# A change to a kernel

A Trainium2 kernel in raw Bass. Each change is traced through the code before it is run; then its result is given, and at the end why.

## The inputs

From the reference program:

~~~python
D_MODEL = 1024
BATCH = 1
SEQ = 512
DEPTH = 2
EPS = 1e-6
NEG_INF = -1e30
FORCE = 1e4
HEAD_DIM = 64
D_MIX = D_MODEL
GDN_HEADS = D_MIX // 4 // HEAD_DIM
GDN_WIDTH = GDN_HEADS * HEAD_DIM
GDN_CONV = 4
GDN_CHUNK = 64
NSA_HEADS = D_MIX // 2 // HEAD_DIM
NSA_WIDTH = NSA_HEADS * HEAD_DIM
NSA_KV_HEADS = 2
NSA_GROUP = NSA_HEADS // NSA_KV_HEADS
NSA_KV_WIDTH = NSA_KV_HEADS * HEAD_DIM
CMP_STRIDE = 16
CMP_LEN = 2 * CMP_STRIDE
SLC_BLOCK = 64
N_SELECT = 16
WINDOW = 512
Q_BLOCK = 128
CONV_WIDTH = D_MIX - GDN_WIDTH - NSA_WIDTH
CONV_GROUPS = 4
CONV_K = 3
ROPE_THETA = 500000.0
ROT_DIM = HEAD_DIM // 4
D_FF = ((8 * D_MODEL + 3 * 256 - 1) // (3 * 256)) * 256
IN_SIZES = (GDN_WIDTH, GDN_WIDTH, GDN_WIDTH, GDN_WIDTH, GDN_HEADS, GDN_HEADS,
            NSA_WIDTH, NSA_KV_WIDTH, NSA_KV_WIDTH, NSA_KV_WIDTH, NSA_KV_WIDTH, NSA_KV_WIDTH, NSA_KV_WIDTH,
            3 * NSA_HEADS, CONV_WIDTH, CONV_WIDTH, CONV_WIDTH)
D_IN = sum(IN_SIZES)
def setup_inputs(seed: int = 0) -> dict:
    key = jax.random.key(seed)
    ks = jax.random.split(key, 20)
    f32 = jnp.float32
    nrm = lambda k, shp, sc: jax.random.normal(k, shp, f32) * sc
    gain = lambda k, shp: 1.0 + 0.02 * jax.random.normal(k, shp, f32)
    dt = jnp.exp(jax.random.uniform(ks[5], (DEPTH, GDN_HEADS), f32) * (jnp.log(0.1) - jnp.log(0.001)) + jnp.log(0.001))
    return {
        "x": nrm(ks[0], (BATCH, SEQ, D_MODEL), 1.0),
        "positions": jnp.tile(jnp.arange(SEQ, dtype=jnp.int32)[None, :], (BATCH, 1)),
        "attn_norm": gain(ks[1], (DEPTH, D_MODEL)),
        "w_in": nrm(ks[2], (DEPTH, D_MODEL, D_IN), D_MODEL ** -0.5),
        "gdn_conv_w": nrm(ks[3], (DEPTH, GDN_CONV, 3 * GDN_WIDTH), GDN_CONV ** -0.5),
        "gdn_a_log": jnp.log(jax.random.uniform(ks[4], (DEPTH, GDN_HEADS), f32, 1.0, 16.0)),
        "gdn_dt_bias": dt + jnp.log(-jnp.expm1(-dt)),
        "gdn_norm": gain(ks[6], (DEPTH, HEAD_DIM)),
        "nsa_q_norm": gain(ks[7], (DEPTH, HEAD_DIM)),
        "nsa_k_norm": gain(ks[8], (DEPTH, 3, HEAD_DIM)),
        "nsa_cmp_pe": nrm(ks[9], (DEPTH, 2, CMP_LEN, HEAD_DIM), 0.1),
        "nsa_cmp_w1": nrm(ks[10], (DEPTH, 2, CMP_LEN * HEAD_DIM, HEAD_DIM), (CMP_LEN * HEAD_DIM) ** -0.5),
        "nsa_cmp_w2": nrm(ks[11], (DEPTH, 2, HEAD_DIM, HEAD_DIM), HEAD_DIM ** -0.5),
        "conv_w": nrm(ks[12], (DEPTH, CONV_K, CONV_WIDTH), CONV_K ** -0.5),
        "w_out": nrm(ks[13], (DEPTH, D_MIX, D_MODEL), D_MIX ** -0.5),
        "ffn_norm": gain(ks[14], (DEPTH, D_MODEL)),
        "w_gate_up": nrm(ks[15], (DEPTH, D_MODEL, 2 * D_FF), D_MODEL ** -0.5),
        "w_down": nrm(ks[16], (DEPTH, D_FF, D_MODEL), D_FF ** -0.5),
    }
def setup_inputs(seed=0):
    import zlib
    import numpy as np
    out = dict(_drawn_inputs(seed))
    spreads = {}
    factors = {'gdn_norm': 6.793, 'nsa_q_norm': 8.0, 'nsa_k_norm': 8.0, 'ffn_norm': 2.808}
    for name, (base, spread) in spreads.items():
        noise = np.random.default_rng([zlib.crc32(name.encode()), seed]).standard_normal(out[name].shape)
        drawn = base * np.exp(spread * noise) if base else spread * noise
        out[name] = __import__('jax').numpy.asarray(drawn.astype(out[name].dtype))
    for name, factor in factors.items():
        out[name] = (out[name] * factor).astype(out[name].dtype)
    return out
~~~

## The kernel

This version passes the check below. Parts that the changes do not touch are left out, as marked.

~~~python
from collections import namedtuple
from contextlib import ExitStack
import numpy as np
import concourse.bass as bass
from concourse import mybir
F32 = mybir.dt.float32
F32R = mybir.dt.float32r
BF16 = mybir.dt.bfloat16
I32 = mybir.dt.int32
ALU = mybir.AluOpType
ACT = mybir.ActivationFunctionType
AX = mybir.AxisListType.X
P = 128
EPS = 1e-6
NEG = -1e30
HEAD = 64
CMP_STRIDE, CMP_LEN = 16, 32
ROPE_THETA = 500000.0
ROT = HEAD // 4
HALF = ROT // 2
SLOT = 288
N_PARAMS = 16
N_PLAIN = 3
N_TSLOTS = 5
T_ORDER = ("T1", "T2", "T4", "T3")
T_READY = (2, 3, 3, 4)
LAG_TRANSPOSE, LAG_PV = 3, 6
N_SLOTS = 24
CMP_SLOTS = (8, 9)
RECUR_SLOTS = (3, 6, 10, 12)
EVACUATE_FIRST = (3, 5, 14)
OG_SLOT = 13
OUT_SLOTS = (22, 23)
RSQRT_SEED = 1597463007.0
Params = namedtuple("Params", "an fn cw scw alog dtb gng qg kg pe_c w2c")
class Semaphores(dict):
    def __init__(self, nc, ctx):
        self.nc, self.ctx = nc, ctx
    def __missing__(self, name):
        self[name] = self.ctx.enter_context(self.nc.semaphore(name))
        return self[name]
    def at(self, name, value, layer):
        return self[name], layer * PER_LAYER.get(name, 0) + value
PER_LAYER = {
    "A": 4, "Dm": 32, "Lmask": 1, "PcT": 2, "TD": 128, "a_hi": 22, "a_lo": 22, "cadd": 4, "cexp": 1,
    "cfac": 1, "cmax": 1, "cmem": 1, "cmp": 3, "cmp_hid": 1, "cmp_kn": 1, "cmp_th": 1, "cmp_u": 1, "cmx": 1,
    "conv": 6, "conv_w": 96, "cprob": 2, "cpt": 2, "cpv": 4, "csc": 2, "cy": 6, "d_in": 64, "d_out": 16, "dabs": 4, "dexp": 4,
    "ev_act": 16, "ev_dve": 10, "exp": 64, "g": 1, "gT": 6, "gback": 6, "gcum": 1, "geg": 1, "geg2": 1, "gexp": 1,
    "gexp1": 1, "gln": 1, "gr": 4, "gram": 4, "gsq": 1, "gsum": 1, "gtm": 6, "gtr": 6, "gy": 1, "gsc": 41, "hhi": 16,
    "hlo": 16, "hop": 20, "hop_act": 8, "hop_dve": 16, "hps": 16, "inverse": 24, "kcT": 1, "kgain": 2, "khi": 2, "klo": 2, "kn": 1, "kps": 2, "kred": 2, "ksq": 2, "mix_hi": 4,
    "mix_lo": 4, "mixc_hi": 2, "mixc_lo": 2, "mixg_hi": 2, "mixg_lo": 2, "mm": 130, "ngth": 1, "nmax": 24, "nq2": 4,
    "norm_gains": 16, "ffn_gains": 16, "oS": 4, "roots": 2, "rootps": 2, "rstd": 2, "rb2": 1, "unscaled": 2, "og": 4, "ogT": 2, "ored": 1, "oroot": 1, "osq": 1, "pTa": 24, "pTd": 24,
    "params": 160, "pscaled": 48, "ptr": 48, "pv": 8, "qdec": 1, "qhi": 4, "qkmask": 1, "qkn": 1, "qlo": 4, "qn": 4,
    "qnT": 4, "qnps": 4, "qps": 4, "qred": 4, "qrms": 1, "qseed": 1, "qsq": 4, "roped": 1, "scan": 1, "score": 24,
# ... lines 55 to 61 stand in the diff
        self.engine, self.sem, self.n = engine, sem, 0
    def __call__(self, instruction):
        self.n += 1
        instruction.then_inc(self.sem, 1)
        self.engine.wait_ge(self.sem, self.n)
def trunk(nc, A, out):
    T, D = A["x"].shape[1:]
    DEPTH = A["w_in"].shape[0]
    DFF = A["w_down"].shape[1]
    NT, KD = T // P, D // P
    GH, NH, NG = D // 4 // HEAD, D // 2 // HEAD, 2
    GW, NW, KW = GH * HEAD, NH * HEAD, NG * HEAD
    NC = T // CMP_STRIDE - 1
    NW1 = NC + 2
    FT = DFF // P // 2
    assert (T, D, GH, NH) == (512, 1024, 4, 8) and FT * 2 * P == DFF
    o = np.cumsum([0, GW, GW, GW, GW, GH, GH, NW] + [KW] * 6 + [3 * NH, GW, GW, GW]).tolist()
    GQ, GK, GV, GZ, GB, GA, NQ, KC, VC, KS, VS, KWN, VWN, NGT, CB, CC, CX = o[:17]
    ZG = GA + GH - GZ
    CHUNKS = [("gq", GQ, 256, "C"), ("gk", GK, 256, "C"), ("gv", GV, 256, "C"), ("zg", GZ, ZG + 3 * NH, "T"),
              ("kv", KS, 512, "A"), ("kv", KS, 512, "B"),
              ("cmp", KC, 256, "C"), ("cc", CC, 256, "C"),
              ("nq", NQ, 512, "A"), ("nq", NQ, 512, "B"),
              ("cx", CX, 256, "C"), ("cb", CB, 256, "C")]
    N_IN = len(CHUNKS)
    N_OUT = 2 * (D // 512)
    OUT_KS = ((2, 3, 6, 7), (0, 1, 4, 5))
    OUT_BANKS = ((2, 3, 0, 1), (4, 5, 6, 7))
    DOWN = [(0, 4), (4, 4), (8, FT - 8)]
    PER_HALF = FT + 2 * len(DOWN)
    FFN0 = N_IN + N_OUT
    N_CHUNKS = FFN0 + 2 * PER_HALF
    def is_fast(cnt):
        return N_PLAIN <= cnt < 2 * FT
    def block_of(c):
        f, i = divmod(c - FFN0, PER_HALF)
        return f * FT + i if c >= FFN0 and i < FT else None
    def chunk_of(cnt):
        return FFN0 + cnt // FT * PER_HALF + cnt % FT
    def splits(c):
        return c + 1 + sum(is_fast(cnt) for cnt in map(block_of, range(FFN0, c + 1)) if cnt is not None)
# ... lines 103 to 118 left out
    def mm_through(n):
        return sum(PAIR_MM[GROUPS[m][1]] if paired(m) else 1 for m in range(n + 1))
    def tile_done(n, t):
        return mm_through(n) - (1 if t == 0 else 0)
    def banks_before(n):
        return sum(len(PAIR_TILES[GROUPS[m][1]]) if paired(m) else 1 for m in range(n))
# ... lines 125 to 135 left out
    with ExitStack() as ctx:
# ... lines 137 to 139 left out
        S = Semaphores(nc, ctx)
# ... lines 141 to 146 left out
        prm = [Params(sb(f"an{l}", [P, KD]), sb(f"fn{l}", [P, KD]), sb(f"cw{l}", [P, 6, 4]), sb(f"scw{l}", [P, 2, 3]),
# ... lines 148 to 163 left out
        hhi = sb("hT_hi", [P, KD, T], F32R)
# ... lines 165 to 167 left out
        hlo = sb("hT_lo", [P, KD, T], F32R)
# ... lines 169 to 187 left out
        ps = ctx.enter_context(nc.psum_tensor("ps", [P, 8, 512], F32))
        def at(off, *shape):
            v = arena[:, off:off + int(np.prod(shape))]
            if len(shape) == 2:
                return v.rearrange("p (a b) -> p a b", a=shape[0])
            if len(shape) == 3:
                return v.rearrange("p (a b c) -> p a b c", a=shape[0], b=shape[1])
            if len(shape) == 4:
                return v.rearrange("p (a b c d) -> p a b c d", a=shape[0], b=shape[1], c=shape[2])
            return v
        junk = pbuf[:, 1024:2048]
        rb = rbt[:]
        sums = at(20480, KD, T)
# ... lines 201 to 289 left out
        def input_hi(act, ks, l):
            for k in ks:
                act.wait_ge(*S.at("hps", k + 1, l))
                nc.scalar.activation(hhi[:, k, :], ps[:, 4 + k % 4, :], ACT.Copy, scale=prm[l].an[:, k:k + 1]
                                     ).then_inc(S["hhi"], 1)
        def input_lo(dve, ks, l):
            for k in ks:
                dve.wait_ge(*S.at("hhi", k + 1, l))
                nc.vector.scalar_tensor_tensor(out=hlo[:, k, :], in0=ps[:, 4 + k % 4, :], scalar=prm[l].an[:, k:k + 1],
                                               in1=hhi[:, k, :].bitcast(F32), op0=ALU.mult, op1=ALU.subtract
                                               ).then_inc(S["hlo"], 1)
        def input_block(t, k):
            return nc.tensor.transpose(ps[:, 4 + k % 4, t * P:(t + 1) * P], x[:, t, k * P:(k + 1) * P], ident[:])
        def load_gains(sp, l):
            p = prm[l]
            sp.dma_start(p.an[:], A["attn_norm"][l].rearrange("(k p) -> p k", p=P)).then_inc(S["norm_gains"], 16)
        def load_params(sp, l):
            p = prm[l]
            sp.dma_start(p.fn[:], A["ffn_norm"][l].rearrange("(k p) -> p k", p=P)).then_inc(S["ffn_gains"], 16)
# ... lines 309 to 407 left out
        def quarter(v, k0, h):
            return v[:, k0:k0 + 4, h * T // 2:(h + 1) * T // 2]
        def a_operand(name, b):
            if name in A_QUARTERS:
                return quarter((hhi, hlo)[b], *A_QUARTERS[name])
            return quarter((shi, slo)[b], *S_QUARTERS[name])
# ... lines 414 to 419 left out
        def loads(c):
            return sum(3 if N_IN <= i < FFN0 else 2 if i >= FFN0 and (i - FFN0) % PER_HALF < FT else 2 if i < N_IN and CHUNKS[i][0] == "zg" else 1
# ... lines 422 to 481 left out
        def sync_layer(sp, l):
            for c in range(2, N_CHUNKS):
# ... lines 484 to 487 left out
                if cnt is not None and is_fast(cnt):
                    sp.wait_ge(*S.at("sum", 1 + 4 * (cnt - N_PLAIN) + 4, l))
# ... lines 490 to 549 left out
        def tensor_layer(pe, l):
            def first_transposes():
                pe.wait_ge(S["consts"], 1)
                keep_warm(14)
                for t in range(NT):
                    pe.wait_ge(S[f"x_in{t}"], 16)
                    for k in range(4):
                        mm = input_block(t, k)
                        if t == NT - 1:
                            mm.then_inc(S["hps"], 1)
                    keep_warm(4 if t < NT - 1 else 12)
                first_transpose(4)
                first_transpose(5)
            def keep_warm(n):
                for _ in range(n):
                    nc.tensor.transpose(ps[:, 3, 0:P], ident[:], ident[:])
            def first_transpose(k):
                pe.wait_ge(*S.at("hlo", k - 3, l))
                for t in range(NT):
                    mm = input_block(t, k)
                mm.then_inc(S["hps"], 1)
            def tile_transposes(t, m):
                pe.wait_ge(*S.at("x_down", 12 + t + 1, m - 1))
                if t == 0:
                    pe.wait_ge(*S.at("hlo", 4, m))
                for k in range(4, KD):
                    mm = input_block(t, k)
                    if t == NT - 1:
                        mm.then_inc(S["hps"], 1)
            def root_rows():
                pe.wait_ge(*S.at("rstd", 1, l))
                for t in range(NT):
                    mm = nc.tensor.transpose(ps[:, 6, t * P:(t + 1) * P], st[:, 8, 8 + t:9 + t].broadcast_to([P, P]), ident[:])
                mm.then_inc(S["rootps"], 1)
            def raw_block(t, k):
                return nc.tensor.transpose(ps[:, k % 4, t * P:(t + 1) * P], x[:, t, k * P:(k + 1) * P], ident[:])
            def raw_first_half():
                pe.wait_ge(*S.at("x_res", NT, l))
                for k in range(KD // 2):
                    for t in range(NT):
                        mm = raw_block(t, k)
                    mm.then_inc(S["hps"], 1)
            def raw_tile(t):
# ... lines 593 to 598 stand in the diff
                        mm.then_inc(S["hps"], 1)
            def first_groups():
                w = CHUNKS[0][2]
                W, h = (slot(whi, 0, KD, w), slot(wlo, 0, KD, w)), (hhi, hlo)
                if l == 0:
                    pe.wait_ge(S["act_first"], NT + 1)
                    for k0 in (0, 2):
                        for ready, part in ((S["hhi"], 0), (S["hlo"], 1)):
                            for k in (k0, k0 + 1):
                                pe.wait_ge(ready, k + 1)
                                for g in range(2):
                                    nc.tensor.matmul(ps[:, in_bank(g), :], W[0][:, k, g * P:(g + 1) * P], h[part][:, k, :],
                                                     start=part == 0 and k == 0, stop=False)
                            if k0:
                                first_transpose(6 + part)
                pe.wait_ge(*S.at("w_hi", 1, l))
                for half in range(0 if l else 1, 2):
                    for g in range(2):
                        if half == 0 and l:
                            pe.wait_ge(*S.at("x_down", 12 + g + 1, l - 1))
                        for ready, part in ((S.at("hhi", 0, l), 0), (S.at("hlo", 0, l), 1)):
                            for k in range(4 * half, 4 * half + 4):
                                pe.wait_ge(ready[0], ready[1] + k + 1)
                                nc.tensor.matmul(ps[:, in_bank(g), :], W[0][:, k, g * P:(g + 1) * P], h[part][:, k, :],
                                                 start=part == 0 and k == 0, stop=False)
                        if half == 0 and g == 0 and l:
                            tile_transposes(NT - 1, l)
                pe.wait_ge(*S.at("w_lo", 1, l))
                for g in range(2):
                    three_pass(ps[:, in_bank(g), :], lambda b, k: W[b][:, k, g * P:(g + 1) * P], lambda b, k: h[b][:, k, :],
                               2, range(KD), False, True, S["mm"])
                    if g == 0:
                        root_rows()
            def three_pass(out_ap, a, b, part, kts, first, last, sem=None):
                ab, bb = ((0, 0), (0, 1), (1, 0))[part]
                for i, k in enumerate(kts):
                    mm = nc.tensor.matmul(out_ap, a(ab, k), b(bb, k), start=first and i == 0,
                                          stop=last and i == len(kts) - 1)
                if sem is not None:
                    mm.then_inc(sem, 1)
            def in_group(n, part):
# ... lines 640 to 653 left out
                h = (hhi, hlo)
# ... lines 655 to 667 left out
            def pair_part(n, t, half, part):
# ... lines 669 to 677 left out
                W, h = (slot(whi, c, KD // 2, 512), slot(wlo, c, KD // 2, 512)), (hhi, hlo)
# ... lines 679 to 697 left out
            def cmp_second():
                pe.wait_ge(*S.at("cmp_hid", 1, l))
                for k in range(2):
                    for g in range(NG):
                        rows = slice(k * HEAD, (k + 1) * HEAD)
                        mm = nc.tensor.matmul(ps[0:NC, (3, 7)[k], g * HEAD:(g + 1) * HEAD],
                                              hid[rows, 0, g * NC:(g + 1) * NC], prm[l].w2c[rows, :],
# ... lines 705 to 876 left out
            def scores(k):
# ... lines 878 to 892 left out
                for i in tiles_of(s):
                    n, c0 = max(256, (i + 1) * P), 256 if i == 1 else 0
                    for part in range(3):
                        for a in range(2):
                            rows = slice(a * HEAD, (a + 1) * HEAD)
                            nc.tensor.matmul(ps[:, b0 + a, c0:c0 + n],
                                             hhi[rows, (p, 4 + p, p)[part], i * P:(i + 1) * P],
                                             hlo[rows, (br, br, 2 + br)[part], 0:n],
# ... lines 901 to 1052 left out
            def ffn_first():
                pe.wait_ge(*S.at("w_lo", splits(FFN0), l))
                W = (slot(whi, FFN0, KD, 256), slot(wlo, FFN0, KD, 256))
                h = (hhi, hlo)
                pe.wait_ge(*S.at("hlo", KD + KD // 2, l))
# ... lines 1058 to 1063 left out
                pe.wait_ge(*S.at("hlo", KD + KD, l))
# ... lines 1065 to 1079 left out
                return mm
            def fast_block(cnt):
                c, j = chunk_of(cnt), cnt - N_PLAIN
                X, Y, Z = (fast_bank(cnt, name) for name in "XYZ")
                if cnt == N_PLAIN:
                    pe.wait_ge(*S.at("gsc", N_PLAIN - 1, l))
                elif cnt == FT:
                    pe.wait_ge(*S.at("x_down", 7, l))
                else:
                    pe.wait_ge(*S.at("gsc", halves_done(cnt - 1, 0), l))
                pe.wait_ge(*S.at("w_lo", splits(c) - 1, l))
                block_product(c, "A11", "B11", X, True, False).then_inc(S["prod"], 1)
                if cnt == N_PLAIN:
                    pe.wait_ge(*S.at("sum_lo", 4, l))
                if cnt == FT:
                    pe.wait_ge(*S.at("x_down", 8, l))
                else:
                    pe.wait_ge(*S.at("up_mul", halves_done(cnt - 1, 0), l))
                pe.wait_ge(*S.at("sum_lo", 4 + 4 * j + 1, l))
                block_product(c, "S1", "T1", Z, True, False).then_inc(S["prod"], 1)
                pe.wait_ge(*S.at("p_copy", 3 * j + 1, l))
                pe.wait_ge(*S.at("sum_lo", 4 + 4 * j + 2, l))
                block_product(c, "S2", "T2", Y, False, False).then_inc(S["prod"], 1)
                pe.wait_ge(*S.at("w_lo", splits(c), l))
                block_product(c, "A12", "B21", X, False, True).then_inc(S["prod"], 1)
                pe.wait_ge(*S.at("p_copy", 3 * j + 3, l))
                pe.wait_ge(*S.at("sum_lo", 4 + 4 * j + 4, l))
                block_product(c, "S3", "T3", Y, False, False).then_inc(S["prod"], 1)
                pe.wait_ge(*S.at("p_add", 2 * j + 1, l))
                block_product(c, "S4", "B22", Z, False, True).then_inc(S["mm"], 1)
                pe.wait_ge(*S.at("p_add", 2 * j + 2, l))
                block_product(c, "A22", "T4", Y, False, True).then_inc(S["mm"], 1)
            for f in range(2):
                for i in range(FT):
                    c, cnt = FFN0 + f * PER_HALF + i, f * FT + i
                    if cnt == 0:
                        ffn_first()
                        continue
                    if is_fast(cnt):
# ... lines 1119 to 1124 stand in the diff
                        if i >= 3:
                            pe.wait_ge(*S.at("up_mul" if s else "gsc", cnt - 1, l))
                        elif f == 1:
                            pe.wait_ge(*S.at("x_down", 4 + 2 * i + s + 1, l))
                        for part in range(3):
                            three_pass(ps[:, ffn_bank(cnt, s), :], lambda b, k: W[b][:, k, s * P:(s + 1) * P],
                                       lambda b, k: h[b][:, k, :], part, range(KD), part == 0, part == 2,
                                       S["mm"] if part == 2 else None)
                for ch in range(2):
                    for q, (k0, kn) in enumerate(DOWN):
                        c = FFN0 + f * PER_HALF + FT + ch * 3 + q
                        pe.wait_ge(*S.at("w_lo", splits(c), l))
                        if ch == 0:
                            pe.wait_ge(*S.at("a_lo", f * FT + k0 + kn, l))
                        W = (slot(whi, c, kn, 512), slot(wlo, c, kn, 512))
                        a = (ahi, alo)
                        for t in range(NT):
                            if q == 0 and f == 0 and ch == 0 and t == 0:
                                pe.wait_ge(*S.at("roots", 2, l))
                            if q == 0 and f == 1 and ch == 0:
                                pe.wait_ge(*S.at("x_down", t + 1, l))
                            for part in range(3):
                                three_pass(ps[:, (4 if ch == 0 else 0) + t, :],
                                           lambda b, k: a[b][:, k0 + k, t * P:(t + 1) * P], lambda b, k: W[b][:, k, :],
                                           part, range(kn), q == 0 and part == 0, q == 2 and part == 2,
                                           S["mm"] if part == 2 else None)
                            if l + 1 < DEPTH and f == 1 and ch == 1:
                                if q == 0 and t == 0:
                                    pe.wait_ge(*S.at("x_down", 12, l))
                                    for k in range(4):
                                        for u in range(NT):
                                            mm = input_block(u, k)
                                        mm.then_inc(S["hps"], 1)
                                if q == 2 and t:
                                    tile_transposes(t - 1, l + 1)
        def scalar_layer(act, l):
            def split_hi(c, l=l):
                if c >= N_CHUNKS:
                    c, l = c - N_CHUNKS, l + 1
# ... lines 1164 to 1173 left out
                nc.scalar.activation(whi[:, c % 2, 0:kt * w], raw[:, c % 2, 0:kt * w], ACT.Copy).then_inc(S["w_hi"], 1)
            def block_hi(c, part):
                act.wait_ge(*S.at(f"w_in{c % 2}", 16 * loads(c), l))
                act.wait_ge(*S.at("mm", mm_count(c - 2), l))
                dst, src = slot(whi, c, KD, 256), slot(raw, c, KD, 256)
                if part == 0:
                    nc.scalar.activation(dst[:, 0:4, 0:P], src[:, 0:4, 0:P], ACT.Copy).then_inc(S["w_hi"], 1)
                else:
                    nc.scalar.activation(dst[:, 4:8, :], src[:, 4:8, :], ACT.Copy).then_inc(S["w_hi"], 1)
            def t_hi(c, n):
                name = T_ORDER[n]
                act.wait_ge(*S.at("sum", 1 + 4 * (block_of(c) - N_PLAIN) + T_READY[n], l))
                nc.scalar.activation(w_operand(c, name, 0), t_bank(name), ACT.Copy).then_inc(S["sum_hi"], 1)
            def sum_hi(q):
                act.wait_ge(*S.at("sum", 1, l))
                k0, h = S_PARTS[q]
                nc.scalar.activation(quarter(shi, k0, h), quarter(sums, k0, h), ACT.Copy).then_inc(S["sum_hi"], 1)
            def copy_p1(cnt):
                act.wait_ge(*S.at("prod", 5 * (cnt - N_PLAIN) + 1, l))
                if cnt == N_PLAIN:
                    act.wait_ge(*S.at("up_mul", N_PLAIN - 1, l))
                elif cnt == FT:
                    act.wait_ge(*S.at("x_down", 8, l))
                nc.scalar.activation(fast_bank(cnt, "Y"), fast_bank(cnt, "X"), ACT.Copy).then_inc(S["p_copy"], 1)
            def copy_u2(cnt):
                act.wait_ge(*S.at("prod", 5 * (cnt - N_PLAIN) + 3, l))
                nc.scalar.activation(u2c, fast_bank(cnt, "Y"), ACT.Copy).then_inc(S["p_copy"], 1)
            def copy_p5(cnt):
                act.wait_ge(*S.at("prod", 5 * (cnt - N_PLAIN) + 2, l))
                nc.scalar.activation(p5c, fast_bank(cnt, "Z"), ACT.Copy).then_inc(S["p_copy"], 1)
            def gate_silu(cnt, h):
                act.wait_ge(*S.at("gsc", halves_done(cnt, h), l))
                v = token_half(ft[:, cnt % 2, :], h) if is_fast(cnt) else ft[:, cnt % 2, :]
                nc.scalar.activation(v, v, ACT.Silu).then_inc(S["silu"], 1)
            def block_a_hi(cnt):
                act.wait_ge(*S.at("up_mul", halves_done(cnt, 1), l))
                nc.scalar.activation(ahi[:, cnt % FT, :], ft[:, cnt % 2, :], ACT.Copy).then_inc(S["a_hi"], 1)
            def raw_hi(c):
                act.wait_ge(*S.at("ffn_gains", 16, l))
                for k in (2 * c, 2 * c + 1):
# ... lines 1214 to 1219 stand in the diff
                name = CHUNKS[GROUPS[n][0]][0]
                root = st[:, 8, 8 + t:9 + t]
                act.wait_ge(*S.at("mm", tile_done(n, t), l))
                b = ps[:, in_bank(n, t), :]
                if name == "kv":
                    i = ev(kv[:, t, :], b, root)
                else:
                    if t == 0:
                        act.wait_ge(*S.at("cmp", 1, l))
                    i = ev(nq[:, t, :].rearrange("p (m a d) -> p a m d", a=2, d=HEAD),
                           b.rearrange("p (a m d) -> p a m d", a=2, d=HEAD), root)
                i.then_inc(S["ev_act"], 1)
            def empty_group(n):
                c, g, _ = GROUPS[n]
                if paired(n):
                    for t in PAIR_TILES[g]:
                        empty_pair(n, t)
                    return
                name = CHUNKS[c][0]
                root = st[:, 8, 8 + g:9 + g]
                act.wait_ge(*S.at("mm", mm_through(n), l))
                b = ps[:, in_bank(n), :]
                if name == "cmp":
                    if g == 0:
                        act.wait_ge(*S.at("vbs", 1, l))
                        act.wait_ge(*S.at("gback", 4, l))
                        act.wait_ge(*S.at("params", 16 * (N_PARAMS - 6), l))
                    act.wait_ge(*S.at("unscaled", g + 1, l))
                    ev(x2[:, g, :, T:XW:2], prm[l].pe_c[:, g, :].rearrange("p (o m) -> p o m", o=1).broadcast_to([P, 2, 16]))
                    for gg in range(2):
                        rows = slice(gg * HEAD, (gg + 1) * HEAD)
                        ev(x2[0:HEAD, g, gg, 0:T], b[rows, :])
                        i = ev(x2[HEAD:P, g, gg, 0:T - 1], b[rows, 1:T])
                elif name == "zg":
                    ev(z[:, g, :], b[:, 0:GW], root)
                    ev(ngt[:, g, :], b[:, ZG:ZG + 3 * NH], root)
                    i = ev(gbuf[:, g, :], b[:, GW:GW + 2 * GH], root)
                else:
                    act.wait_ge(*S.at("gtr", 6, l))
                    i = ev(ccb[:, g, :], b[:, :])
                i.then_inc(S["ev_act"], 1)
            def hop_act(s):
# ... lines 1262 to 1268 left out
                else:
                    nc.scalar.activation(cMT[t % 2], b.rearrange("p (h c) -> p h c", h=GH), ACT.Copy, scale=-1.0
# ... lines 1271 to 1286 left out
            if l == 0:
# ... lines 1288 to 1290 left out
                nc.scalar.activation(whi[:, 0, 0:half], raw[:, 0, 0:half], ACT.Copy).then_inc(S["act_first"], 1)
                input_hi(act, range(2, 4), l)
                act.wait_ge(S["prefetched0"], 16)
                nc.scalar.activation(whi[:, 0, half:2 * half], raw[:, 0, half:2 * half], ACT.Copy).then_inc(S["w_hi"], 1)
# ... lines 1295 to 1303 left out
            for n in range(len(GROUPS)):
# ... lines 1305 to 1319 left out
                if n == 23:
                    act.wait_ge(*S.at("cmp_u", 1, l))
                    nc.scalar.activation(hid[:, 2, :], hid[:, 1, :], ACT.Tanh, scale=0.7978845608028654
# ... lines 1323 to 1338 left out
                if n == 9:
                    act.wait_ge(*S.at("gy", 1, l))
                    nc.scalar.activation(gsc[:, 1, :].rearrange("p (t h) -> p t h", t=NT), gbuf[:, :, 0:GH],
                                         ACT.Tanh, scale=0.5)
                    nc.scalar.activation(prm[l].alog[:], prm[l].alog[:], ACT.Exp)
                    nc.scalar.activation(gsc[:, 8, :], gsc[:, 8, :], ACT.Exp, scale=-1.0).then_inc(S["gexp"], 1)
# ... lines 1345 to 1355 left out
                if n == 12:
                    act.wait_ge(*S.at("gtr", 6, l))
                    nc.scalar.activation(zt, z, ACT.Tanh, scale=0.5).then_inc(S["zth"], 1)
# ... lines 1359 to 1362 left out
                if 13 <= n <= 16:
# ... lines 1364 to 1367 left out
                    for h in range(GH):
                        i = nc.scalar.activation(dB[:, h, :], ps[:, 7, h * P:(h + 1) * P], ACT.Abs, scale=-1.0,
# ... lines 1370 to 1374 left out
                    nc.scalar.activation(dA, dB, ACT.Exp, scale=-1.0).then_inc(S["dexp"], 1)
                if paired(n) and g == 5:
                    split_hi(used + 2)
                if n == 23:
                    act.wait_ge(*S.at("vprod", 1, l))
                    nc.scalar.activation(ngt[:], ngt[:], ACT.Tanh, scale=0.5).then_inc(S["ngth"], 1)
# ... lines 1381 to 1409 left out
            for br in range(2):
                act.wait_ge(*S.at("kps", br + 1, l))
                ev(hlo[:, br, :], ps[:, K_BANKS[br], :]).then_inc(S["khi"], 1)
# ... lines 1413 to 1415 left out
            def query_hi(m):
                act.wait_ge(*S.at("qps", m + 1, l))
                ev(hhi[:, m, :], ps[:, Q_BANKS[m], :]).then_inc(S["qhi"], 1)
# ... lines 1419 to 1439 left out
            unroped_T(1)
            unroped_T(2)
            query_hi(1)
            unroped_T(3)
            query_hi(2)
            for k in range(N_SLOTS + LAG_TRANSPOSE):
                if k == 1:
                    query_hi(3)
                if k % 6 == 5 and k >= 11:
                    mix_hi((k - 11) // 6)
                if k in EVACUATE_FIRST:
                    evacuate(k - LAG_TRANSPOSE)
                if k < N_SLOTS:
                    exp(k, 0)
                if 0 <= k - LAG_TRANSPOSE < N_SLOTS and k not in EVACUATE_FIRST:
                    evacuate(k - LAG_TRANSPOSE)
                if k < N_SLOTS:
                    exp(k, 1)
                if k == N_SLOTS + 1:
                    act.wait_ge(*S.at("pv", 7, l))
                    split_hi(13)
                if k == 4:
                    act.wait_ge(*S.at("cmax", 1, l))
                    nc.scalar.activation(Pc, Pc, ACT.Exp).then_inc(S["cexp"], 1)
                if k in CMP_SLOTS:
                    par = CMP_SLOTS.index(k)
                    act.wait_ge(*S.at("cpt", par + 1, l))
                    ev(PcT[:, par, :], ps[:, 7, :]).then_inc(S["PcT"], 1)
                if k == OG_SLOT + 1:
                    act.wait_ge(*S.at("state", NT, l))
                    nc.scalar.activation(zt, og, ACT.Square).then_inc(S["osq"], 1)
                if k in (OG_SLOT + 2, OG_SLOT + 3):
                    m = k - OG_SLOT - 2
                    ev(ahi[:, 6 + m, :], ccb[:, m, :]).then_inc(S["mixc_hi"], 1)
                if k in OUT_SLOTS:
                    m = OUT_SLOTS.index(k)
                    act.wait_ge(*S.at("ogT", m + 1, l))
                    ev(ahi[:, m, :], ps[:, 7, :]).then_inc(S["mixg_hi"], 1)
            mix_hi(NH // 2 - 1)
            split_hi(N_IN + 2)
# ... lines 1480 to 1485 stand in the diff
            for t in range(NT):
                if t == NT - 1:
                    split_hi(FFN0 + 1)
                    raw_hi(2)
# ... lines 1490 to 1495 stand in the diff
                for i in range(FT + 1):
                    c, cnt = FFN0 + f * PER_HALF + i, f * FT + i
                    nxt = block_of(c + 1)
                    prepare = nxt is not None and is_fast(nxt)
                    if c > FFN0:
                        if prepare:
                            block_hi(c + 1, 0)
                        elif i:
                            split_hi(c + 1)
                    if cnt == 1:
                        for q in range(4):
                            sum_hi(q)
                    if i:
                        gate_silu(cnt - 1, 1)
                    fast = i < FT and is_fast(cnt)
                    if fast:
                        copy_p1(cnt)
                    if prepare:
                        t_hi(c + 1, 0)
                    if i:
                        block_a_hi(cnt - 1)
                    if prepare:
                        t_hi(c + 1, 1)
                    if fast:
                        copy_p5(cnt)
                        copy_u2(cnt)
                    if prepare:
                        t_hi(c + 1, 2)
                        t_hi(c + 1, 3)
                        block_hi(c + 1, 1)
                    if fast:
                        gate_silu(cnt, 0)
                for i in range(FT, PER_HALF):
                    c = FFN0 + f * PER_HALF + i
                    if f == 0 and i == PER_HALF - 2:
                        block_hi(c + 2, 0)
                        for n in range(4):
                            t_hi(c + 2, n)
                        block_hi(c + 2, 1)
                    elif c + 2 <= N_CHUNKS and not (f == 0 and i == PER_HALF - 1):
# ... lines 1536 to 1546 left out
        def pool_layer(pool, chain, l):
# ... lines 1548 to 1628 left out
            nc.gpsimd.tensor_tensor(z.rearrange("p t (h d) -> p (t h) d", d=HEAD), z.rearrange("p t (h d) -> p (t h) d", d=HEAD),
                                    prm[l].gng[:].rearrange("p (o d) -> p o d", o=1).broadcast_to([P, NT * GH, HEAD]), ALU.mult
# ... lines 1631 to 1697 left out
        def vector_layer(dve, chain, l):
# ... lines 1699 to 1701 left out
            def raw_lo(c):
                for k in (2 * c, 2 * c + 1):
                    dve.wait_ge(*S.at("hhi", KD + k + 1, l))
                    V.scalar_tensor_tensor(out=hlo[:, k, :], in0=ps[:, k % 4, :], scalar=prm[l].fn[:, k:k + 1],
                                           in1=hhi[:, k, :].bitcast(F32), op0=ALU.mult, op1=ALU.subtract
                                           ).then_inc(S["hlo"], 1)
# ... lines 1708 to 1714 left out
            def conv(j):
# ... lines 1716 to 1722 left out
                chain(V.tensor_scalar(y, v[:, 0:T], prm[l].cw[:, j, 3:4], None, ALU.mult))
                for d in range(1, 4):
                    ins = V.scalar_tensor_tensor(out=y[:, d:T], in0=v[:, 0:T - d], scalar=prm[l].cw[:, j, 3 - d:4 - d],
# ... lines 1726 to 1743 left out
            def cmp_norm(piece):
# ... lines 1745 to 1756 left out
                if piece == 2:
                    newton()
                    newton()
                    for g in range(NG):
                        cols = slice(g * HEAD, (g + 1) * HEAD)
                        ins = V.scalar_tensor_tensor(out=kcn[0:NC, 0, cols], in0=kcn[0:NC, 0, cols], scalar=y[:, g:g + 1],
                                                     in1=prm[l].kg[0:NC, 0, :], op0=ALU.mult, op1=ALU.mult)
# ... lines 1764 to 1783 left out
            def gates():
# ... lines 1785 to 1789 left out
                chain(V.tensor_tensor(th4(y), gbuf[:, :, GH:2 * GH], row4(prm[l].dtb), ALU.add))
# ... lines 1791 to 1796 left out
                V.scalar_tensor_tensor(out=th4(gsc[:, 0, :]), in0=th4(a), scalar=-1.0, in1=row4(prm[l].alog), op0=ALU.mult,
# ... lines 1798 to 1841 left out
            def diag_merge():
# ... lines 1843 to 1852 left out
                prod = dtmp.rearrange("p (r c m) -> p r c m", r=16, c=8)
                v3, t3 = vT.rearrange("p (c k) -> p c k", c=8), ps[:, HALF_BANK, P:2 * P].rearrange("p (r c) -> p r c", r=16)
                chain(V.tensor_tensor(prod, row(Dm[:, 16:32, 0:16]), big(th), ALU.mult))
                V.tensor_reduce(v3.rearrange("p c k -> p k c"), prod, AX, ALU.add).then_inc(S["vprod"], 1)
                dve.wait_ge(*S.at("vprod", 1, l))
                dve.wait_ge(*S.at("img_act", 2, l))
                chain(V.tensor_tensor(prod, row(Ti[:, 1]), big(v3), ALU.mult))
                chain(V.tensor_reduce(t3, prod, AX, ALU.add, negate=True))
# ... lines 1861 to 1869 left out
            def short_conv(m):
                v, y = cpre[:, m, 0:T], ccb[:, m, :]
                chain(V.tensor_scalar(y, v, prm[l].scw[:, m, 2:3], None, ALU.mult))
                for d in range(1, 3):
                    chain(V.scalar_tensor_tensor(out=y[:, d:T], in0=v[:, 0:T - d], scalar=prm[l].scw[:, m, 2 - d:3 - d],
# ... lines 1875 to 1882 left out
            def k_norm(br):
                k, r3 = k4(br), st[:, 5, br * 8:(br + 1) * 8].rearrange("p (t g o) -> p t g o", t=NT, o=1)
                chain(V.tensor_tensor(k, k, r3.broadcast_to([P, NT, NG, HEAD]), ALU.mult))
                V.tensor_tensor(k, k, prm[l].kg[:, 1 + br:2 + br, :].rearrange("p (o a) d -> p o a d", o=1)
# ... lines 1887 to 1905 left out
            def q_norm(t):
# ... lines 1907 to 1911 left out
                V.tensor_tensor(q3, q3, prm[l].qg[:].rearrange("p (o d) -> p o d", o=1).broadcast_to([P, NH, HEAD]), ALU.mult
# ... lines 1913 to 2008 left out
            def key_lo(br):
                dve.wait_ge(*S.at("khi", br + 1, l))
                lo_part(hlo[:, 2 + br, :], ps[:, K_BANKS[br], :], hlo[:, br, :], S["klo"])
            def query_lo(m):
                dve.wait_ge(*S.at("qhi", m + 1, l))
                lo_part(hhi[:, 4 + m, :], ps[:, Q_BANKS[m], :], hhi[:, m, :], S["qlo"])
# ... lines 2015 to 2089 left out
            def lo_part(dst, full, hi, done):
                V.tensor_tensor(dst, full, hi.bitcast(F32), ALU.subtract).then_inc(done, 1)
# ... lines 2092 to 2098 left out
                if k < N_SLOTS:
                    maximum(k)
                if 0 < k <= N_SLOTS:
                    invert_sum(k - 1)
                if 0 <= k - LAG_TRANSPOSE < N_SLOTS and k not in EVACUATE_FIRST:
                    evacuate(k - LAG_TRANSPOSE)
                if k % 6 == 5 and k >= 11:
                    mix_lo((k - 11) // 6)
                if k == 1:
                    query_lo(2)
                    query_lo(3)
                if k == 2:
                    cmp_softmax(0)
                if k == LAG_TRANSPOSE:
                    recurrence(0, 0)
                    cmp_softmax(1)
                if k == 5:
                    cmp_softmax(2)
                if k in RECUR_SLOTS and k != LAG_TRANSPOSE:
                    recurrence(RECUR_SLOTS.index(k), 0)
                if k - 1 in RECUR_SLOTS:
                    recurrence(RECUR_SLOTS.index(k - 1), 1)
                if OG_SLOT + 2 <= k < OG_SLOT + 6:
                    gdn_finish(k - OG_SLOT - 2)
                if k in (OG_SLOT + 6, OG_SLOT + 7):
                    m = k - OG_SLOT - 6
                    dve.wait_ge(*S.at("mixc_hi", m + 1, l))
                    lo_part(alo[:, MIX_LO[6 + m], :], ccb[:, m, :], ahi[:, 6 + m, :], S["mixc_lo"])
                if k in OUT_SLOTS:
                    m = OUT_SLOTS.index(k)
                    dve.wait_ge(*S.at("mixg_hi", m + 1, l))
                    lo_part(alo[:, MIX_LO[m], :], ps[:, 7, :], ahi[:, m, :], S["mixg_lo"])
            mix_lo(NH // 2 - 1)
            for pair in range(2):
                for t in range(NT):
                    dve.wait_ge(*S.at("mm", mm_count(N_IN + 2 * pair) + t + 1, l))
                    xs = x[:, t, pair * 512:(pair + 1) * 512]
                    V.tensor_tensor(xs, ps[:, OUT_BANKS[pair][t], :], xs, ALU.add).then_inc(S["x_res"], 1)
                raw_lo(2 * pair)
# ... lines 2138 to 2148 stand in the diff
                    chain(V.tensor_tensor(dst, in0, in1, op))
                dve.nop().then_inc(S["sum"], 1)
            def token_sums_lo(q):
                dve.wait_ge(*S.at("sum_hi", q + 1, l))
                k0, h = S_PARTS[q]
                lo_part(quarter(slo, k0, h), quarter(sums, k0, h), quarter(shi, k0, h), S["sum_lo"])
            def t_sum(c, n):
                b = half_blocks(slot(raw, c, KD, 256))
                j, name = block_of(c) - N_PLAIN, T_ORDER[n]
                if n == 0:
                    dve.wait_ge(*S.at(f"w_in{c % 2}", 16 * loads(c), l))
                    dve.wait_ge(*S.at("sum_lo", 4 + 4 * j, l))
                if name in ("T2", "T4"):
                    dve.wait_ge(*S.at("sum", 1 + 4 * j + n, l))
                in0, in1 = {"T1": (b["12"], b["11"]), "T3": (b["22"], b["12"]),
                            "T2": (b["22"], t_bank("T1")), "T4": (b["21"], t_bank("T2"))}[name]
                V.tensor_tensor(t_bank(name), in0, in1, ALU.subtract).then_inc(S["sum"], 1)
            def t_lo(c, n):
                j, name = block_of(c) - N_PLAIN, T_ORDER[n]
                if n == 0:
                    dve.wait_ge(*S.at("mm", mm_count(c - 2), l))
                dve.wait_ge(*S.at("sum_hi", 4 + 4 * j + n + 1, l))
                lo_part(w_operand(c, name, 1), t_bank(name), w_operand(c, name, 0), S["sum_lo"])
            def z_add(cnt):
                dve.wait_ge(*S.at("p_copy", 3 * (cnt - N_PLAIN) + 3, l))
                Z = fast_bank(cnt, "Z")
                V.tensor_tensor(Z, Z, u2c, ALU.add).then_inc(S["p_add"], 1)
            def c22_add(cnt):
                dve.wait_ge(*S.at("prod", 5 * (cnt - N_PLAIN) + 5, l))
                V.tensor_tensor(p5c, fast_bank(cnt, "Y"), p5c, ALU.add).then_inc(S["p_add"], 1)
            def gate_scale(cnt, h):
                if is_fast(cnt):
                    dve.wait_ge(*(S.at("mm", mm_count(chunk_of(cnt)), l) if h else S.at("prod", 5 * (cnt - N_PLAIN) + 4, l)))
                    dst, src, r = token_half(ft[:, cnt % 2, :], h), fast_bank(cnt, "XY"[h]), token_half(rb, h)
                else:
                    dve.wait_ge(*S.at("mm", mm_count(chunk_of(cnt)) - 1, l))
                    dst, src, r = ft[:, cnt % 2, :], ps[:, ffn_bank(cnt, 0), :], rb
                if cnt >= 2:
                    dve.wait_ge(*S.at("a_lo", cnt - 1, l))
                V.tensor_tensor(dst, src, r, ALU.mult).then_inc(S["gsc"], 1)
            def gate_up(cnt, h):
                dve.wait_ge(*S.at("silu", halves_done(cnt, h), l))
                g = ft[:, cnt % 2, :]
                if is_fast(cnt):
                    dve.wait_ge(*(S.at("p_add", 2 * (cnt - N_PLAIN) + 2, l) if h else S.at("mm", mm_count(chunk_of(cnt)) - 1, l)))
# ... lines 2194 to 2293 left out
~~~

## The check

Each version is built for the chip and then run in the instruction-level simulator with its race detector on. The run must end, and the outputs must be finite and agree with the reference within bounds. A version can fail by a data race, a semaphore race, a deadlock, NaN or inf, wrong values, a read of memory that it has not written, or a refusal by the build. The simulator fills memory that was never written with NaN and refuses most reads of bytes that still belong to an earlier tile.

## Change 1, to the kernel above

~~~diff
--- before.py
+++ after.py
@@ -55,7 +55,7 @@
     "silu": 41, "ssq1": 8, "ssq_next": 8, "state": 4, "szero": 1, "tdzero": 1, "img_act": 2, "img_dve": 4, "imgzero": 1, "solved": 1, "vprod": 1, "up_mul": 41,
     "vbs": 1, "vcr": 1, "vnew": 4, "w1": 32, "wS": 4, "w_hi": 69, "w_in0": 624, "w_in1": 640, "w_lo": 69, "x_down": 16,
     "x_res": 8, "zgate": 1, "zth": 1,
-    "prod": 95, "p_copy": 57, "p_add": 38, "sum": 77, "sum_hi": 80, "sum_lo": 80,
+    "prod": 95, "p_copy": 57, "full": 8, "p_add": 38, "sum": 77, "sum_hi": 80, "sum_lo": 80,
 }
 class Chain:
     def __init__(self, engine, sem):
@@ -593,6 +593,7 @@
                 pe.wait_ge(*S.at("x_res", NT + t + 1, l))
                 if t == 0:
                     pe.wait_ge(*S.at("hlo", KD + KD // 2, l))
+                    pe.wait_ge(*S.at("full", KD // 2, l))
                 for k in range(KD // 2, KD):
                     mm = raw_block(t, k)
                     if t == NT - 1:
@@ -1119,6 +1120,8 @@
                         fast_block(cnt)
                         continue
                     pe.wait_ge(*S.at("w_lo", splits(c), l))
+                    if cnt == 1:
+                        pe.wait_ge(*S.at("full", KD, l))
                     W = (slot(whi, c, KD, 256), slot(wlo, c, KD, 256))
                     h = (hhi, hlo)
                     for s in range(2):
@@ -1214,6 +1217,11 @@
                     act.wait_ge(*S.at("hps", KD + k + 1, l))
                     nc.scalar.activation(hhi[:, k, :], ps[:, k % 4, :], ACT.Copy, scale=prm[l].fn[:, k:k + 1]
                                          ).then_inc(S["hhi"], 1)
+            def raw_full(c):
+                for k in range(4 * c, 4 * c + 4):
+                    act.wait_ge(*S.at("hlo", KD + k + 1, l))
+                    nc.scalar.activation(sums[:, k, :], ps[:, k % 4, :], ACT.Copy, scale=prm[l].fn[:, k:k + 1]
+                                         ).then_inc(S["full"], 1)
             def ev(dst, src, scale=1.0):
                 return nc.scalar.activation(dst, src, ACT.Copy, scale=scale)
             def empty_pair(n, t):
@@ -1480,6 +1488,7 @@
             split_hi(N_IN + 3)
             raw_hi(0)
             raw_hi(1)
+            raw_full(0)
             for t in range(NT):
                 norm_square_part(act, t, l)
             split_hi(FFN0)
@@ -1490,6 +1499,7 @@
                     raw_hi(3)
                 act.wait_ge(*S.at("x_res", NT + t + 1, l))
                 norm_square_part(act, NT + t, l)
+            raw_full(1)
             act.wait_ge(*S.at("rootps", 2, l))
             ev(rb, ps[:, 6, :]).then_inc(S["roots"], 1)
             for f in range(2):
@@ -2138,11 +2148,8 @@
                 raw_lo(2 * pair + 1)
             token_roots()
             def token_sums():
-                dve.wait_ge(*S.at("hlo", KD + KD, l))
+                dve.wait_ge(*S.at("full", KD, l))
                 a11, a12, a21, a22 = ((k0, h) for h in range(2) for k0 in (0, 4))
-                for q in (a11, a21, a22):
-                    V.tensor_tensor(quarter(sums, *q), quarter(hhi, *q).bitcast(F32), quarter(hlo, *q).bitcast(F32), ALU.add)
-                chain(V.tensor_tensor(quarter(sums, *a12), quarter(hhi, *a12).bitcast(F32), quarter(hlo, *a12).bitcast(F32), ALU.add))
                 q11, q12, q21, q22 = (quarter(sums, *q) for q in (a11, a12, a21, a22))
                 for dst, in0, in1, op in ((q22, q21, q22, ALU.add), (q21, q11, q21, ALU.subtract),
                                           (q11, q22, q11, ALU.subtract), (q12, q12, q11, ALU.subtract)):
~~~

### Trace

1. Hunks in order.
 - `PER_LAYER` gains `"full": 8`.
 - `raw_tile(0)` on the PE queue gains a wait `full >= KD // 2`; it touches PSUM banks 0..3.
 - The non-fast gate/up path gains `full >= KD` at `cnt == 1`; it touches `ffn_bank(1, s)`.
 - `raw_full(c)` is new on ScalarE: it reads `ps[:, k % 4, :]` and `fn`, writes `sums[:, k, :]`, and increments `full`.
 - `raw_full(0)` is called after `raw_hi(1)`.
 - `raw_full(1)` is called after the second norm loop, before the `rootps` wait.
 - `token_sums` waits on `full` instead of `hlo` and loses four DVE adds.

2. Semaphore count and values. `raw_full(0)` runs k = 0..3 and `raw_full(1)` runs k = 4..7, one increment each, so 8 per layer. In layer 0 the waits are for 4 and 8; in layer 1 `S.at` gives 8+4 = 12 and 8+8 = 16. Only ScalarE increments `full`, in queue order, so each threshold can be met by one set of increments only. The printed table, with `full`, holds about 141 names; a few more such as `consts`, `act_first`, `x_in0..3` and `prefetched0` stand outside it. That stays under the 256 on the core, of which some are reserved, so space likely closes.

3. Does `raw_full` read the right PSUM data? For k = 0 it waits `hlo >= KD + 1 = 9`. That increment comes from `raw_lo(0)`, which waited for `hhi >= 9`, from `raw_hi(0)`, which waited for `hps >= 9`, the end of the raw transposes of k = 0. So bank 0 holds the complete transposed block. For k = 3, `hlo >= 12` and bank 3. For k = 4, `hlo >= 13` and bank 0, after the last tile of `raw_tile`, whose increment comes at `t == NT - 1`. For k = 7, `hlo >= 16` and bank 3. All within 16 per layer.

4. Do ScalarE and VectorE meet in one bank? The Trainium skill's PSUM page counts even two reads by different engines in one bank and quadrant as a collision. ScalarE reads bank k only after DVE has finished `raw_lo` on that k. DVE may then be on bank k+1, another bank. After k = 3 DVE moves to pair 1, which reads `OUT_BANKS[1] = (4, 5, 6, 7)`; after k = 7 it goes to `token_roots`, whose body is not printed. DVE's next printed access to banks 0..3 is `raw_lo(2)`, which needs `hhi >= 13`; `raw_hi(2)` comes after `raw_full(0)` on the ScalarE queue. No overlap found on the printed lines.

5. Can the PE overwrite banks 0..3 while ScalarE reads them? Previously `hlo >= KD + 4` sufficed at `raw_tile(0)`; the new reader comes after that increment, so that wait alone would not. The added `pe.wait_ge(*S.at("full", KD // 2, l))` closes it: all four reads are complete before the k = 4..7 transposes start. Tiles 1..3 follow in PE order. Pair 1 of the out projection writes banks 4..7, so it needs no such guard.

6. The second half: who writes banks 0..3 next? `ffn_first` for cnt 0 waits `hlo >= KD + KD // 2` for its first products and `hlo >= KD + KD` for the rest. Could its banks lie in 0..3? Its first part is gated only at `hlo >= 12`, while the k = 4..7 blocks sit in banks 0..3 and are still to be read by `raw_hi` and `raw_lo`. A bank among 0..3 there would already destroy the passing version's input. So the banks accumulated from the start are among 4..7; the lines 1058-1079 and `ffn_bank` are not printed, and a bank first opened after `hlo >= 16` cannot be excluded from the print. From cnt 1 on, `full >= KD` stands ahead of the matmuls, and cnt 2 and the fast blocks follow in PE order. The second root rows are read from bank 6, `ev(rb, ps[:, 6, :])`, away from the read banks.

7. Deadlock, followed around. ScalarE order: `raw_hi(0)`, `raw_hi(1)`, `raw_full(0)`. The last needs `hlo >= 12`, from DVE `raw_lo(0)` and `raw_lo(1)`, which come straight after the pair-0 `x_res` adds and need only `hhi` 9..12, already issued. So `raw_full(0)` needs nothing later on ScalarE. PE at `raw_tile(0)` needs `full >= 4`, which needs no later PE work.

8. `raw_full(1)` comes after the loop with `raw_hi(2)`, `raw_hi(3)` and the last `norm_square_part`. It needs `hlo >= 16` from DVE `raw_lo(2)` and `raw_lo(3)`, printed before `token_roots()`. DVE reaches them once pair 1 is added. `token_roots` presumably wants the ScalarE squares, and those are ahead of `raw_full(1)`. ScalarE then waits `rootps >= 2`; the PE producer stands before or inside `ffn_first` as far as the code shows, and the new PE wait is at cnt 1, for `full` increments that ScalarE issues before the `rootps` wait. Whether root rows came before or after cnt 1, no cycle goes through `full`. `token_sums` on DVE waits for `full >= 8`, also earlier on ScalarE. No cycle.

9. Are the `sums` bytes free when ScalarE writes them? `sums = at(20480, KD, T)` covers arena elements 20480..24575. The first write moves forward from after `hlo >= 16` to `hlo >= 12`, while pair 1 of the out projection may still be reading `ahi` and `alo`. Do those overlap? FT = 2816 // 128 // 2 = 11, so `ahi` and `alo` take 11*512 = 5632 elements each; their offsets are left out. All eight mix blocks feed pair 0 as well, so attention producers of them are finished before `x_res` reaches 4, and the chain mm → x_res → hps → hhi → hlo orders them before ScalarE's write. Only the mix operands themselves stay live, and the printed lines do not put them at 20480. No overlap can be shown.

10. The other users of `sums`. In the previous layer the last of them are `sum_hi` on ScalarE and `token_sums_lo` on DVE. Both finish long before, in the FFN: the DVE ones are followed by `x_down` and `hlo` increments of the next layer. In this layer the first reader is DVE after `full >= 8`, so all eight slices are written and ordered. `sum_hi(q)` still waits `sum >= 1`, raised by `dve.nop()` after chained adds.

11. The removed adds. The last was chained, which ordered the other three on DVE before the in-place ops. Now the producer is ScalarE with completion increments, so the first op `q22 = q21 + q22` needs only the `full` wait, and each following op is chained. `Chain` counts for itself, so one call fewer leaves it consistent. `hhi` and `hlo` lose a reader, which removes hazards only.

12. Values. Before: hi + lo, where lo = `ps*fn - hi`. Now: `ps * fn` from ACT Copy in fp32. These agree to rounding. The layout matches: `quarter(sums, k0, h)` slices the same k and token axes as `hhi`. `fn` is loaded, because `raw_hi` on the same queue waits `ffn_gains`. The operands are legal: ScalarE may read PSUM and write fp32 SBUF, with a `[128,1]` scale.

13. Weighing. No fault follows from the printed lines. The riskiest new access is the later ScalarE read of banks 0..3, closed by `full >= KD // 2` in `raw_tile` and `full >= KD` at `cnt == 1`. The early `sums` write into the arena, with the offsets of `ahi` and `alo` not printed, remains as a residual data-race risk. The forecast is a pass.

Verdict before the run: it passes the check (chance of passing: 82 in 100).

### Result

The version passed the check.

## Why change 1 passed

A near version failed with a data race:

~~~text
PsumBankConflict: PSUM bank conflict (core 0): Activation READ(ps) and the earlier DVE READ(ps) both use PSUM bank 0, partitions 0-31, and nothing orders them: the earlier instruction is DVE instruction #411 and engine Activation is only synchronized with DVE instructions through #410.
[cut]
~~~

From that version to this one:

~~~diff
--- before.py
+++ after.py
@@ -1220,4 +1220,5 @@
             def raw_full(c):
                 for k in range(4 * c, 4 * c + 4):
+                    act.wait_ge(*S.at("hlo", KD + k + 1, l))
                     nc.scalar.activation(sums[:, k, :], ps[:, k % 4, :], ACT.Copy, scale=prm[l].fn[:, k:k + 1]
                                          ).then_inc(S["full"], 1)
~~~

`raw_full` makes ScalarE read PSUM banks that VectorE also reads in `raw_lo`. The easiest break is this read against read. The Trainium skill's PSUM page counts reads by two engines in one bank and quadrant as a collision, and the checker's message applies the same rule.

The near version lacked `act.wait_ge(*S.at("hlo", KD + k + 1, l))`. Its message names Activation READ(ps) and DVE READ(ps) in bank 0, with Activation synchronized through #410 only and #411 unordered. Likely the pair is `raw_full(0)` and `raw_lo` at k = 0: Activation had followed DVE as far as the last pair 0 `x_res` add, through `hps`, and the next DVE instruction is that `raw_lo`. For k = 0 the wait asks for `hlo >= 9`, which that `raw_lo` raises on completing, so the two reads are ordered.

Two further lines guard the new reader against TensorE. `pe.wait_ge(*S.at("full", KD // 2, l))` holds back `raw_tile(0)`, which rewrites banks 0 to 3; `pe.wait_ge(*S.at("full", KD, l))` at `cnt == 1` holds back the later FFN products. Removing either is not run. `token_sums` waits for `full >= 8`, after all eight slices are written.

On a chip. No chip run of this version is shown, and a pass in the simulator leaves that open.

The trace in hindsight. The forecast was right. Step 4 decided it: it named the ScalarE and VectorE read collision and closed it on the `hlo` wait, the line whose absence failed in the near version. Step 5 closed the TensorE overwrite.

One detail of step 9 is false: the first write to `sums`, at k = 0, waits for `hlo >= 9`, as step 3 says, and not for 12. The ordering that step 9 draws from `x_res` holds at 9 as well.

Steps 6 and 9 left doubts on left-out lines: the banks of `ffn_first`, and arena offsets of `ahi` and `alo` against `sums`. The pass settles both for the simulator only. Step 8 guessed what `token_roots` waits on ("presumably"); the run ended, so no deadlock arose there. Step 4 also left the body of `token_roots` unseen, and the pass reported no conflict.

To carry over. When an added instruction makes a second engine read a PSUM bank and quadrant that another engine reads, check that one of the two reads waits for the other to complete, and that the next writer there waits for the new reader.
